# A change to a kernel

A Trainium2 kernel in raw Bass. Each change is traced through the code before it is run; then its result is given, and at the end why.

## The inputs

From the reference program:

~~~python
D_MODEL = 1024
BATCH = 1
SEQ = 128
DEPTH = 1
DEC_BATCH = 1
DEC_SEQ = 1024
PAST_LEN = 256
GRID_W = 64
MIX_WIDTH = D_MODEL
POOL_WIDTH = MIX_WIDTH // 4
POOL_WINDOWS = (2, 4, 8, 16)
N_POOL_GROUPS = len(POOL_WINDOWS)
POOL_GROUP = POOL_WIDTH // N_POOL_GROUPS
NA_WIDTH = MIX_WIDTH // 2
NA_HEAD_DIM = 64
NA_HEADS = NA_WIDTH // NA_HEAD_DIM
NA_ROWS = 8
NA_COLS = 16
Q_BLOCK = 128
DN_WIDTH = MIX_WIDTH - POOL_WIDTH - NA_WIDTH
DN_HEAD_DIM = 64
DN_HEADS = DN_WIDTH // DN_HEAD_DIM
DN_CONV = 4
DN_CHUNK = 64
N_EXPERTS = 16
N_EXPERT_GROUPS = 4
EXPERTS_PER_GROUP = N_EXPERTS // N_EXPERT_GROUPS
TOP_K = 2
D_EXPERT = 512
IN_SIZES = (POOL_WIDTH, NA_WIDTH, NA_WIDTH, NA_WIDTH, 3 * DN_WIDTH, DN_WIDTH, 2 * DN_HEADS, 2 * DN_HEADS)
IN_WIDTH = sum(IN_SIZES)
EPS = 1e-6
F32 = jnp.float32
kernel_name = 'hybrid_pool_natten_deltanet_moe_diffusion_step'
~~~

The reference program's inputs, by name, type and shape:

~~~text
x_prompt: float32 [1, 128, 1024]
x_sample: float32 [1, 1024, 1024]
cache_na_k: float32 [1, 1, 8, 256, 64]
cache_na_v: float32 [1, 1, 8, 256, 64]
state_dn: float32 [1, 1, 2, 4, 64, 64]
c: float32 [1, 1024]
c_ctx: float32 [1024]
norm1_g: float32 [1, 1024]
norm2_g: float32 [1, 1024]
w_ada: float32 [1, 1024, 6144]
b_ada: float32 [1, 6144]
w_in: float32 [1, 1024, 2832]
w_out: float32 [1, 1024, 1024]
w_pool: float32 [1, 4, 64, 64]
pool_scale: float32 [1, 256]
q_norm_g: float32 [1, 64]
k_norm_g: float32 [1, 64]
rpb: float32 [1, 8, 15, 31]
dn_conv_w: float32 [1, 4, 768]
dn_a_log: float32 [1, 2, 4]
dn_dt_bias: float32 [1, 2, 4]
dn_norm_g: float32 [1, 64]
w_router: float32 [1024, 16]
b_router: float32 [16]
w_gate: float32 [1, 16, 1024, 512]
w_up: float32 [1, 16, 1024, 512]
w_down: float32 [1, 16, 512, 1024]
~~~

## The kernel

This version passes the check below. Parts that the changes do not touch are left out, as marked.

~~~python
import concourse.bass as bass
from concourse import mybir
F32 = mybir.dt.float32
U32 = mybir.dt.uint32
F32R = mybir.dt.float32r
ALU = mybir.AluOpType
ACT = mybir.ActivationFunctionType
AX = mybir.AxisListType
P = 128
D = 1024
KD = D // P
CTX, LAT = 128, 1024
N_TOK = CTX + LAT
NT = N_TOK // P
POOL_W, NA_W, DN_W = 256, 512, 256
HEAD = 64
NA_H, DN_H = NA_W // HEAD, DN_W // HEAD
# ... lines 18 to 35 left out
UNITS = 6
# ... lines 37 to 58 left out
GROUPS = [(COL_Z, DN_W + 4 * DN_H, "zba", 0, 37880, 40056),
# ... lines 60 to 71 left out
def load_projection(sp, s, d, g):
    col, width = GROUPS[g][:2]
    src = d["w_in"][0].rearrange("(k p) n -> p k n", p=P)[:, :, col:col + width]
# ... lines 75 to 77 left out
def views(nc, s):
    base = (nc.sbuf_base + 31) // 32 * 32
    arena = nc.alloc_sbuf_tensor("arena", [P, s.WORDS], F32)
    s.arena = arena
    def view(at, *shape):
        n = 1
        for x in shape:
            n *= x
        assert at + n <= s.WORDS, (at, n)
        v = arena[:, at:at + n]
        if len(shape) == 2:
            v = v.rearrange("p (a b) -> p a b", a=shape[0])
        elif len(shape) == 3:
            v = v.rearrange("p (a b c) -> p a b c", a=shape[0], b=shape[1])
        return v
# ... lines 93 to 98 left out
    s.view = view
# ... lines 100 to 104 left out
    s.colmask, s.before, s.ones = cst("colmask"), cst("before"), cst("ones")
    s.grid16, s.token, s.over_id = cst("grid16"), cst("token"), cst("over_id")
    at = CST_W
# ... lines 108 to 136 left out
    for g, (_, width, _, _, x_at, high_at) in enumerate(GROUPS):
        s.w_whole.append(parts(f"w_whole{g}", x_at, KD, width, dtype=F32))
        s.w_low.append(parts(f"w_low{g}", x_at, KD, width))
        s.w_high.append(parts(f"w_high{g}", high_at, KD, width))
# ... lines 141 to 150 left out
    s.qk_ss = view(51188, 2 * NT * NA_H)
    s.qk_r = view(51332, 2 * NT * NA_H)
    s.kgain_row = view(51476, HEAD)
    s.kn_ctx = view(51540, NA_W)
    s.late_ring = [view(at, KD, 512) for at in (7680, 44824, 48920)]
    s.mod_late = [view(34400 + 512 * i, 512) for i in range(2)]
    s.bias = [view(21604 + 896 * i, 14, GRID) for i in range(2)]
    s.bias_mid = [view(23396 + 576 * i, 9, GRID) for i in range(2)]
    s.weights = [view(24548 + 832 * i, 832) for i in range(2)]
    s.wT = [view(26212 + 896 * i, 7 * P) for i in range(2)]
    s.at_m1, s.at_max, s.at_nm, s.at_sum, s.at_inv = [view(28004 + 4 * i, 4) for i in range(5)]
    s.o_naT = view(3072, 4, N_TOK)
    s.o_dn = view(7680, NT, DN_W)
    s.qkv_tm = view(21604, NT, 3 * DN_W)
    at = 28516
    s.a_log = view(at, 8); at += 8
    s.dt_bias = view(at, 8); at += 8
    s.a_in, s.a_abs, s.g, s.cum, s.g_rest, s.beta, s.beta_eg, s.dn_ss = [view(at + NT * 8 * i, NT, 8) for i in range(8)]
    at += 8 * NT * 8
    s.dn_sq = [view(at + 512 * i, 512) for i in range(2)]; at += 1024
    s.S_ctx = view(at, 2, 4, HEAD); at += 512
    s.S_lat = view(at, 2, 4, HEAD); at += 512
    s.fin_r = view(at, NT * DN_H); at += 36
# ... lines 174 to 179 stand in the diff
     s.Y) = [[view(at + 1024 * j + 512 * i, 512) for i in range(2)] for j in range(14)]
    at += 14 * 1024
    s.swT = [view(14656 + 512 * i, 512) for i in range(2)]
    s.sqd = [view(15680 + 512 * i, 512) for i in range(2)]
    s.sqT, s.skT, s.skbT, s.swT, s.sqd = [[v[0:HEAD, :] for v in pair] for pair in (s.sqT, s.skT, s.skbT, s.swT, s.sqd)]
    assert at <= 53120, at
    s.o_poolT = view(14656, 2, N_TOK)
    s.o_dnT = view(16960, 2, N_TOK)
    s.pool_a = view(16704, POOL_ROW)
    s.pool_b = view(17888, POOL_ROW)
    s.pool_rc = view(19072, 2, POOL_ROW)
    s.w_pool = view(47348, 2, HEAD)
    s.w_out = view(21604, KD, D)
    s.g1_row = view(31700, 2, D)
    s.xr_ring = [view(19264 + D * i, D) for i in range(2)]
    s.x1 = view(42784, NT, D)
    s.h2T_ring = [view(9984 + D * i, KD, P) for i in range(2)]
# ... lines 197 to 204 left out
    at = 52000
# ... lines 206 to 211 left out
    at = 27648
# ... lines 213 to 245 left out
def stage_modulation(nc, s, d):
    sem = s.sem
# ... lines 248 to 255 left out
    with nc.Block() as block:
        @block.sync
        def _(sp):
# ... lines 259 to 272 left out
            for t in range(NT):
                src = d["x_prompt"][0] if t == 0 else d["x_sample"][0, (t - 1) * P:t * P, :]
                sp.dma_start(s.x_all[:, t, :], src).then_inc(s.x_in[t], 16)
            sp.dma_start(d["rpb_rows"].rearrange("r (n w) -> r n w", w=RPB_W),
                         d["rpb"][0].rearrange("h r w -> (h r) w").unsqueeze(1).to_broadcast([NA_H * 15, RPB_REP, RPB_W])).then_inc(stored, 16)
            sp.wait_ge(stored, 16)
        @block.scalar
        def _(act):
# ... lines 281 to 283 left out
            for t in range(NT):
                act.wait_ge(s.x_in[t], 16)
# ... lines 286 to 322 left out
def stage_norm1(nc, s, d):
    sem = s.sem
# ... lines 325 to 328 left out
    with nc.Block() as block:
# ... lines 330 to 351 left out
        def _(dve):
            nc.vector.reciprocal(s.rstd, s.rstd).then_inc(rstd_done, 1)
# ... lines 354 to 381 left out
def stage_project(nc, s, d):
    sem = s.sem
# ... lines 384 to 388 left out
    units = []
    for g, (_, width, kind, first, _, _) in enumerate(GROUPS):
        if kind in ("dn", "pool"):
            for c in range(width // P):
                row, ctx_at, lat_at = ((s.pool_fm[:, c], POOL_CTX, POOL_LAT) if kind == "pool" else
                                       (s.qkv_fm[:, first + c], CONV_CTX, CONV_LAT))
                for at in range(0, N_TOK, THIRD):
                    outs = [(0, P, row[:, ctx_at:ctx_at + P]), (P, THIRD, row[:, lat_at:lat_at + THIRD - P])] if at == 0 else \
                        [(0, THIRD, row[:, lat_at + at - P:lat_at + at - P + THIRD])]
                    units.append((g, (c * P, P), (at, THIRD), outs))
        else:
            for i in range(NT):
                units.append((g, None, (i * P, P), [(0, width, tm_dst[kind][:, i, first:first + width])]))
    last_of = {u[0]: i for i, u in enumerate(units)}
# ... lines 403 to 411 left out
    def out_of(i):
        g, wc, (t0, n), _ = units[i]
        return s.bank[i % 4][:, 0:(n if wc else GROUPS[g][1])]
    with nc.Block() as block:
        @block.sync
        def _(sp):
# ... lines 418 to 426 left out
            sp.dma_start(d["out_v"][0, 0].rearrange("h p d -> p h d"),
                         s.v_tm[:, 0, :].rearrange("p (h d) -> p h d", h=NA_H)).then_inc(v_stored, 16)
# ... lines 429 to 437 left out
        def _(act):
# ... lines 439 to 445 left out
            for i in range(0, len(units), 2):
                act.wait_ge(product, i + 1)
                for a, b, dst in units[i][3]:
# ... lines 449 to 458 left out
        def _(dve):
# ... lines 460 to 464 left out
            for i in range(1, len(units), 2):
                dve.wait_ge(product, i + 1)
                for a, b, dst in units[i][3]:
# ... lines 468 to 489 left out
        def _(pe):
            for i, (g, wc, (t0, n), _) in enumerate(units):
                if i == 0 or units[i - 1][0] != g:
# ... lines 493 to 496 left out
                for k in range(KD):
                    for n_pass, (a, b) in enumerate(((0, 0), (0, 1), (1, 0))):
# ... lines 499 to 504 left out
def stage_heads(nc, s, d):
    sem = s.sem
# ... lines 507 to 512 left out
    with nc.Block() as block:
        @block.sync
        def _(sp):
            for i in range(2):
                rows = slice(i * P, (i + 1) * P)
                sp.dma_start(s.kc_tm[:, i, :].rearrange("p (h d) -> p h d", h=NA_H),
                             d["cache_na_k"][0, 0, :, rows, :].rearrange("h p d -> p h d")).then_inc(cache_in, 16)
                sp.dma_start(s.vc_tm[:, i, :].rearrange("p (h d) -> p h d", h=NA_H),
                             d["cache_na_v"][0, 0, :, rows, :].rearrange("h p d -> p h d")).then_inc(cache_in, 16)
            sp.dma_start(s.kgain_row, d["k_norm_g"].to_broadcast([P, HEAD])).then_inc(gain_in, 16)
            sp.wait_ge(kn_done, 1)
            sp.dma_start(d["out_k"][0, 0].rearrange("h p d -> p h d"),
                         s.kn_ctx.rearrange("p (h d) -> p h d", h=NA_H)).then_inc(kn_stored, 16)
            sp.wait_ge(kn_stored, 16)
        @block.scalar
        def _(act):
            for j, (t, w) in enumerate(tiles):
# ... lines 530 to 537 left out
            for j, (t, w) in enumerate(tiles):
# ... lines 539 to 543 left out
        def _(dve):
            for j, (t, w) in enumerate(tiles):
                dve.wait_ge(squared, j + 1)
                nc.vector.tensor_reduce(s.qk_ss[:, j * NA_H:(j + 1) * NA_H],
                                        s.sq_ring[j % 2].rearrange("p (h d) -> p h d", h=NA_H), AX.X, ALU.add).then_inc(summed, 1)
            dve.wait_ge(std_done, 1)
            nc.vector.reciprocal(s.qk_r, s.qk_r).then_inc(r_done, 1)
            dve.wait_ge(r_done, 1)
            for j, (t, w) in enumerate(tiles):
                x = tm[w][:, t, :].rearrange("p (h d) -> p h d", h=NA_H)
                r = s.qk_r[:, j * NA_H:(j + 1) * NA_H].unsqueeze(2).to_broadcast([P, NA_H, HEAD])
                nc.vector.tensor_tensor(x, x, r, ALU.mult).then_inc(scaled, 1)
                if j == 1:
                    dve.wait_ge(scaled, 2)
                    dve.wait_ge(gain_in, 16)
                    nc.vector.tensor_tensor(s.kn_ctx.rearrange("p (h d) -> p h d", h=NA_H), x,
                                            s.kgain_row.unsqueeze(1).to_broadcast([P, NA_H, HEAD]), ALU.mult).then_inc(kn_done, 1)
        @block.tensor
        def _(pe):
# ... lines 563 to 567 left out
            for j, (t, w) in enumerate(tiles):
# ... lines 569 to 583 left out
def stage_attention(nc, s, d):
    sem = s.sem
# ... lines 586 to 589 left out
    inverse, normed, mixed, mixed_read, chain = [sem("at_" + n) for n in ("inverse", "normed", "mixed", "mixed_read", "chain")]
    tiles = query_tiles()
    units = [(h, q) for h in range(NA_H) for q in range(len(tiles))]
    U, Q = len(units), len(tiles)
    def local(q):
        return 0 if tiles[q][2] is None else tiles[q][2] * GRID
    def width(q):
        return P if tiles[q][2] is None else local(q) + PAST
# ... lines 598 to 600 left out
            return [(0, P, 0, False)]
        full = [(b * P, min(P, local(q) - b * P), 1 + r0 // 2 + b, False) for b in range((n + 1) // 2)]
        return full + [(local(q) + b * P, P, b, True) for b in range(PAST // P)]
    def scores(u):
        return s.pair[u % 3]
    with nc.Block() as block:
        @block.sync
        def _(sp):
            load_late(sp, s, d, 0)
            for h in range(NA_H):
                if h >= 2:
                    sp.wait_ge(biased, Q * (h - 1))
                    sp.wait_ge(bias_ready, h - 1)
                for a in range(2):
                    src = bass.AP(tensor=d["rpb_rows"].tensor, offset=(h * 15 + 1 - a) * RPB_ROW + 15,
                                  ap=[[RPB_W - 1, GRID], [RPB_ROW, 14], [1, GRID]])
                    sp.dma_start(s.bias[h % 2][a * GRID:(a + 1) * GRID], src).then_inc(bias_in[h % 2], 16)
# ... lines 618 to 624 stand in the diff
                pool.wait_ge(chain, 3 * h + 1)
                nc.gpsimd.tensor_copy(m, b[:, 2:11, :]).then_inc(chain, 1)
                pool.wait_ge(chain, 3 * h + 2)
                nc.gpsimd.memset(m[0:GRID, 8, :], NEG)
# ... lines 629 to 634 stand in the diff
            pool.wait_ge(rows_zeroed, 16 * OVER)
        @block.scalar
        def _(act):
            def turned_out(u):
                h, q = units[u]
                n = min(len(blocks(q)), 4) * P
                act.wait_ge(turned, u + 1)
                if u >= 2:
                    act.wait_ge(mixed, u - 1)
                nc.scalar.copy(s.wT[u % 2][:, 0:n], s.pair[u % 3][:, 0:n]).then_inc(act_out, 1)
            def weigh(u):
                h, q = units[u]
                act.wait_ge(neg_max, u + 1)
                w = s.weights[u % 2][:, 0:width(q)]
                nc.scalar.activation(w, w, ACT.Exp, bias=s.at_nm[:, u % 4:u % 4 + 1],
                                     accum_out=s.at_sum[:, u % 4:u % 4 + 1]).then_inc(weighted, 1)
            def mixed_out(u):
                h, q = units[u]
                half, t = slice((h % 2) * HEAD, (h % 2 + 1) * HEAD), tiles[q][0]
                act.wait_ge(mixed, u + 1)
                nc.scalar.copy(s.o_naT[half, h // 2, t * P:(t + 1) * P], s.bank[6 + u % 2][half, 0:P]).then_inc(mixed_read, 1)
# ... lines 656 to 663 left out
        def _(dve):
            def turned_out(u):
                h, q = units[u]
# ... lines 667 to 674 left out
            def biased_max(u):
                h, q = units[u]
                t, r0, n, m0 = tiles[q]
                dve.wait_ge(scored, u + 1)
                if u >= 2:
                    dve.wait_ge(turned, u - 1)
                if q == 0:
                    dve.wait_ge(bias_ready, h + 1)
                w, L = s.weights[u % 2], local(q)
                mx, nm = s.at_max[:, u % 4:u % 4 + 1], s.at_nm[:, u % 4:u % 4 + 1]
                if n is None:
                    nc.vector.tensor_scalar(w[:, 0:P], scores(u)[:, 0:P], 1.0, None, ALU.mult, ALU.max, accum_out=mx).then_inc(biased, 1)
                else:
                    bias = s.bias_mid[h % 2] if n == 9 else s.bias[h % 2][:, m0:m0 + n, :]
                    m1 = s.at_m1[:, u % 4:u % 4 + 1]
                    nc.vector.tensor_tensor_reduce(out=w[:, 0:L], in0=scores(u)[:, 0:L],
                                                   in1=bias.rearrange("p a b -> p (a b)"), scale=1.0, scalar=NEG,
                                                   op0=ALU.add, op1=ALU.max, accum_out=m1).then_inc(part_max, 1)
                    dve.wait_ge(part_max, h * (Q - 1) + q + 1)
                    nc.vector.tensor_scalar(w[:, L:L + PAST], scores(u)[:, L:L + PAST], 1.0, m1, ALU.mult, ALU.max,
# ... lines 695 to 714 stand in the diff
        def _(pe):
            def score(u):
                h, q = units[u]
                t, r0, n, _ = tiles[q]
                half, hp = slice((h % 2) * HEAD, (h % 2 + 1) * HEAD), h // 2
                if u >= 3:
                    pe.wait_ge(act_out, u - 2)
                    pe.wait_ge(dve_out, u - 2)
                qT = s.qT[half, hp, t * P:(t + 1) * P]
                out = scores(u)
                if n is None:
                    mm = nc.tensor.matmul(out[:, 0:P], qT, s.kT[half, hp, 0:CTX], start=True, stop=True)
                else:
                    L, k0 = local(q), CTX + r0 * GRID
                    nc.tensor.matmul(out[:, 0:512], qT, s.kT[half, hp, k0:k0 + 512], start=True, stop=True)
                    if L > 512:
                        nc.tensor.matmul(out[:, 512:L], qT, s.kT[half, hp, k0 + 512:k0 + L], start=True, stop=True)
                    mm = nc.tensor.matmul(out[:, L:L + PAST], qT, s.kcT[half, hp, :], start=True, stop=True)
                mm.then_inc(scored, 1)
            def turn(u):
                h, q = units[u]
                pe.wait_ge(normed, u + 1)
                for b, (col, n, _, _) in enumerate(blocks(q)):
                    tr = nc.tensor.transpose(s.pair[u % 3][0:n, b * P:(b + 1) * P], s.weights[u % 2][:, col:col + n], s.ident)
                tr.then_inc(turned, 1)
            def mix(u):
                h, q = units[u]
                half = slice((h % 2) * HEAD, (h % 2 + 1) * HEAD)
# ... lines 743 to 747 left out
                for b, (_, n, tile, cached) in enumerate(every):
                    v = (s.vc_tm if cached else s.v_tm)[0:n, tile, h * HEAD:(h + 1) * HEAD]
                    mm = nc.tensor.matmul(s.bank[6 + u % 2][half, 0:P], v, s.wT[u % 2][0:n, b * P:(b + 1) * P],
# ... lines 751 to 763 left out
def stage_dn_prepare(nc, s, d):
    b_in, rows_stored = [[s.sem(f"{n}{i}") for i in range(2)] for n in ("late_b_in", "late_stored")]
    rows_done, rows_ready = s.sem("late_rows_done"), s.sem("late_rows_ready")
    sem = s.sem
# ... lines 768 to 777 left out
    with nc.Block() as block:
        @block.sync
        def _(sp):
            sp.dma_start(s.a_log, d["dn_a_log"].rearrange("a b c -> a (b c)").to_broadcast([P, G2])).then_inc(small_in, 16)
            sp.dma_start(s.dt_bias, d["dn_dt_bias"].rearrange("a b c -> a (b c)").to_broadcast([P, G2])).then_inc(small_in, 16)
# ... lines 783 to 787 left out
            for i, n in enumerate(LATE):
                if i >= 2:
                    sp.wait_ge(rows_stored[i % 2], 16 * (i // 2))
                sp.dma_start(s.mod_late[i % 2][0:2, :], d["b_ada"][:, n * 512:(n + 1) * 512].to_broadcast([2, 512])).then_inc(b_in[i % 2], 16)
# ... lines 792 to 799 left out
        def _(dve):
            done = [0]
            def link(ins):
                done[0] += 1
                ins.then_inc(chain, 1)
                dve.wait_ge(chain, done[0])
# ... lines 806 to 811 left out
            link(nc.vector.tensor_tensor(s.a_in, a_raw, s.dt_bias.unsqueeze(1).to_broadcast([P, NT, G2]), ALU.add))
# ... lines 813 to 818 left out
            nc.vector.tensor_tensor(s.g, s.a_in, s.a_log.unsqueeze(1).to_broadcast([P, NT, G2]), ALU.mult).then_inc(g_done, 1)
# ... lines 820 to 828 left out
            nc.vector.reciprocal(s.dn_ss, s.dn_ss).then_inc(r_done, 1)
# ... lines 830 to 832 left out
            for t in range(NT):
                qk = s.qkv_tm[:, t, 0:512].rearrange("p (h d) -> p h d", h=8)
                nc.vector.tensor_tensor(qk, qk, s.dn_ss[:, t, :].unsqueeze(2).to_broadcast([P, 8, HEAD]), ALU.mult)
# ... lines 836 to 878 left out
                    pe.wait_ge(dve_out, t - 1)
                for c in range(6):
                    bank = s.bank[2 * (t % 2) + c // 4]
                    tr = nc.tensor.transpose(bank[:, (c % 4) * P:(c % 4 + 1) * P], s.qkv_fm[:, c, tile_col(t):tile_col(t) + P], s.ident)
                tr.then_inc(turned, 1)
                if t % 4 == 3:
                    late_rows(t // 4)
            pe.wait_ge(g_done, 1)
            nc.tensor.matmul(s.bank[4][:, 0:36], s.tri_f, s.g[:, :, 0:4], start=True, stop=True)
            nc.tensor.matmul(s.bank[4][:, 36:72], s.tri_b, s.g[:, :, 4:8], start=True, stop=True)
            nc.tensor.matmul(s.bank[4][:, 72:144], s.block, s.g, start=True, stop=True).then_inc(cum_done, 1)
            for i in range(2, len(LATE)):
                late_rows(i)
def stage_dn_scan(nc, s, d):
    sem = s.sem
    both = lambda name: [sem(f"{name}_{x}") for x in "fb"]
    state_in, state_out, start = sem("state_in"), s.out_sem["state_out"], sem("dn_start")
# ... lines 896 to 902 stand in the diff
    tile_of = lambda n, r: 0 if n == 0 else (n if r == 0 else NT - n)
    dirs = (0, 1)
    level = (s.level_f, s.level_b)
    strict = (s.strict_f, s.strict_b)
    tri = (s.tri_f, s.tri_b)
    W = 4 * P
    def heads(v, n=P):
        return v.rearrange("p (h a) -> p h a", h=4)
    def over_heads(m):
        return m.unsqueeze(1).to_broadcast([P, 4, P])
    def chunk_order(r):
        return (0, 1) if r == 0 else (1, 0)
    def end_col(r, c):
        return c * HEAD + (HEAD - 1 if r == 0 else 0)
    with nc.Block() as block:
        @block.sync
        def _(sp):
            for r in dirs:
                sp.dma_start(s.S_lat[0:HEAD, r], d["state_dn"][0, 0, r].rearrange("h k v -> k h v")).then_inc(state_in, 16)
            for c in range(2):
                sp.dma_start(s.pool_rc[:, c], d["pool_counts"][:, c]).then_inc(counts_in[c], 16)
            for r in dirs:
                sp.wait_ge(s_ready[r], 2)
                sp.dma_start(d["out_state"][0, 0, r].rearrange("h k v -> k h v"), s.S_ctx[0:HEAD, r]).then_inc(state_out, 16)
            sp.wait_ge(state_out, 32)
        @block.gpsimd
        def _(pool):
            linked = [0]
            def link(ins):
                linked[0] += 1
                ins.then_inc(pool_chain, 1)
                pool.wait_ge(pool_chain, linked[0])
# ... lines 935 to 948 left out
            for n in range(NT):
                for r in dirs:
# ... lines 951 to 953 left out
                    k = heads(s.qkv_tm[:, t, 256:512])
                    v = heads(s.qkv_tm[:, t, 512:768])
                    col = lambda x: x[:, t, r * 4:r * 4 + 4].unsqueeze(2).to_broadcast([P, 4, HEAD])
                    nc.gpsimd.tensor_tensor(heads(s.kb[r]), k, col(s.beta), ALU.mult).then_inc(kb_ready[r], 1)
                    if n >= 1:
                        pool.wait_ge(step_done[r], 2 * n)
                    nc.gpsimd.tensor_tensor(heads(s.vb[r]), v, col(s.beta), ALU.mult)
                    nc.gpsimd.tensor_tensor(heads(s.kg[r]), k, col(s.beta_eg), ALU.mult)
                    nc.gpsimd.tensor_tensor(heads(s.kd[r]), k, col(s.g_rest), ALU.mult).then_inc(kv_ready[r], 1)
# ... lines 963 to 967 left out
        def _(act):
            for n in range(NT):
                for r in dirs:
# ... lines 971 to 976 left out
                for r in dirs:
# ... lines 978 to 981 left out
                    if n >= 1:
                        act.wait_ge(s_ready[r], 2 * n)
                    nc.scalar.activation(s.eb[r], b[3], ACT.Exp).then_inc(decay[r], 1)
                for r in dirs:
                    act.wait_ge(l_turned[r], n + 1)
                    nc.scalar.copy(s.LT[r], s.bank[4 * r + 1]).then_inc(lt_ready[r], 1)
                for m in range(1, 7):
                    for r in dirs:
                        act.wait_ge(x_turned[r], 6 * n + m)
                        nc.scalar.copy(s.Z[r], s.bank[4 * r + 3]).then_inc(z_ready[r], 1)
                for r in dirs:
# ... lines 993 to 997 left out
        def _(dve):
            done = [0]
            def link(ins):
                done[0] += 1
                ins.then_inc(chain, 1)
                dve.wait_ge(chain, done[0])
            nc.vector.memset(s.o_dn, 0.0)
            nc.vector.memset(s.S_ctx, 0.0).then_inc(start, 1)
            dve.wait_ge(start, 1)
            for n in range(NT):
                for r in dirs:
# ... lines 1009 to 1012 left out
                    gc = s.cum[:, t, r * 4:r * 4 + 4].unsqueeze(2).to_broadcast([P, 4, P])
                    link(nc.vector.tensor_tensor(heads(s.pos[r]), heads(b[3]), gc, ALU.subtract))
                    link(nc.vector.tensor_scalar(s.neg[r], s.pos[r], 0.0, None, ALU.min))
                    nc.vector.tensor_scalar(s.pos[r], s.pos[r], 0.0, None, ALU.max).then_inc(diff[r], 1)
                for r in dirs:
# ... lines 1018 to 1020 left out
                    link(nc.vector.tensor_tensor(heads(s.dec[r]), heads(s.dec[r]), over_heads(strict[r]), ALU.mult))
                    nc.vector.tensor_tensor(s.L[r], b[0], s.dec[r], ALU.mult).then_inc(l_ready[r], 1)
                    dve.wait_ge(l_ready[r], n + 1)
                    link(nc.vector.tensor_tensor(heads(s.X[r]), heads(s.L[r]), over_heads(level[r][:, 0, :]), ALU.mult))
                    nc.vector.scalar_tensor_tensor(heads(s.X[r]), heads(s.X[r]), -1.0, over_heads(s.ident), ALU.mult, ALU.add).then_inc(x_ready[r], 1)
                for r in dirs:
                    b = s.bank[4 * r:4 * r + 4]
                    link(nc.vector.tensor_tensor(heads(s.decT[r]), heads(s.decT[r]), over_heads(tri[r]), ALU.mult))
                    nc.vector.tensor_tensor(s.attT[r], b[2], s.decT[r], ALU.mult)
                    dve.wait_ge(decay[r], 2 * n + 2)
                    if n >= 1:
                        dve.wait_ge(step_done[r], 2 * n)
                    nc.vector.tensor_tensor(s.sqd[r], s.sqT[r], s.eb[r][0:HEAD, :], ALU.mult).then_inc(qd_ready[r], 1)
                for m in range(1, 6):
                    for r in dirs:
                        b = s.bank[4 * r:4 * r + 4]
                        dve.wait_ge(y_done[r], 5 * n + m)
                        nc.vector.tensor_tensor(heads(s.Y[r]), heads(b[0]), over_heads(level[r][:, m, :]), ALU.mult).then_inc(y_ready[r], 1)
                    for r in dirs:
                        b = s.bank[4 * r:4 * r + 4]
                        dve.wait_ge(dx[r], 5 * n + m)
                        nc.vector.tensor_tensor(s.X[r], s.X[r], b[1], ALU.subtract).then_inc(x_ready[r], 1)
                for r in dirs:
                    if n == 1 and r == 0:
# ... lines 1045 to 1053 stand in the diff
                        nc.vector.tensor_tensor(s.vn[r][rows], s.su[r][rows], b[0][rows, 0:4 * HEAD], ALU.subtract).then_inc(v_ready[r], 1)
                    for r in dirs:
                        t = tile_of(n, r)
# ... lines 1057 to 1066 stand in the diff
                        dve.wait_ge(o_ready[r], 2 * n + j + 1)
        @block.tensor
        def _(pe):
            for n in range(NT):
                for r in dirs:
                    t, b = tile_of(n, r), s.bank[4 * r:4 * r + 4]
                    pe.wait_ge(kb_ready[r], n + 1)
                    if n == 0 and r == 0:
                        pe.wait_ge(start, 1)
                    if n >= 1:
                        pe.wait_ge(o_ready[r], 2 * n)
                        pe.wait_ge(s_ready[r], 2 * n)
                    for h in range(4):
                        cols = slice(h * P, (h + 1) * P)
                        nc.tensor.transpose(b[0][0:HEAD, cols], s.qkv_tm[:, t, h * HEAD:(h + 1) * HEAD], s.ident)
                        nc.tensor.transpose(b[1][0:HEAD, cols], s.qkv_tm[:, t, 256 + h * HEAD:256 + (h + 1) * HEAD], s.ident)
                        tr = nc.tensor.transpose(b[2][0:HEAD, cols], s.kb[r][:, h * HEAD:(h + 1) * HEAD], s.ident)
                    tr.then_inc(turned[r], 1)
                    for h in range(4):
                        g = s.g[:, t, r * 4 + h:r * 4 + h + 1].to_broadcast([P, P])
                        mm = nc.tensor.matmul(b[3][:, h * P:(h + 1) * P], g, tri[r], start=True, stop=True)
                    mm.then_inc(spread[r], 1)
                for r in dirs:
# ... lines 1090 to 1097 left out
                for r in dirs:
# ... lines 1099 to 1111 left out
                for m in range(1, 6):
                    for r in dirs:
# ... lines 1114 to 1120 left out
                        mm.then_inc(y_done[r], 1)
                    for r in dirs:
                        b = s.bank[4 * r:4 * r + 4]
                        pe.wait_ge(z_ready[r], 6 * n + m)
                        pe.wait_ge(y_ready[r], 5 * n + m)
# ... lines 1126 to 1128 left out
                        mm.then_inc(dx[r], 1)
                for r in dirs:
                    turn_x(r, 6)
                for r in dirs:
# ... lines 1133 to 1140 left out
                for j in range(2):
                    for r in dirs:
                        c = chunk_order(r)[j]
                        rows, b = slice(c * HEAD, (c + 1) * HEAD), s.bank[4 * r:4 * r + 4]
                        S = (s.S_ctx if n == 0 else s.S_lat)[0:HEAD, r]
# ... lines 1146 to 1149 left out
                        pe.wait_ge(s_ready[r], 2 * n + j) if 2 * n + j else None
                        for h in range(4):
                            hd = slice(h * HEAD, (h + 1) * HEAD)
                            mm = nc.tensor.matmul(b[0][rows, hd], heads(s.swT[r])[0:HEAD, h, rows], S[:, h, :], start=True, stop=True)
                        mm.then_inc(ws_done[r], 1)
                    for r in dirs:
                        c = chunk_order(r)[j]
                        rows, b = slice(c * HEAD, (c + 1) * HEAD), s.bank[4 * r:4 * r + 4]
                        S = (s.S_ctx if n == 0 else s.S_lat)[0:HEAD, r]
                        pe.wait_ge(v_ready[r], 2 * n + j + 1)
                        if j == 0:
                            pe.wait_ge(qd_ready[r], n + 1)
                        else:
                            pe.wait_ge(o_ready[r], 2 * n + 1)
                        for h in range(4):
                            hd = slice(h * HEAD, (h + 1) * HEAD)
                            nc.tensor.matmul(b[2][rows, hd], heads(s.sqd[r])[0:HEAD, h, rows], S[:, h, :], start=True, stop=True)
                            nc.tensor.matmul(b[1][rows, hd], heads(s.attT[r])[rows, h, rows], s.vn[r][rows, hd], start=True, stop=True)
                            mm = nc.tensor.matmul(b[3][0:HEAD, hd], s.kd[r][rows, hd], s.vn[r][rows, hd], start=True, stop=True)
                        mm.then_inc(step_done[r], 1)
def stage_output(nc, s, d):
    sem = s.sem
# ... lines 1172 to 1178 stand in the diff
    h_turned, h_act, h_dve, logits_done = sem("h2_turned"), sem("h2_act_out"), sem("h2_dve_out"), sem("logits_done")
    o4 = s.o_dn.rearrange("p t (h d) -> p (t h) d", h=DN_H)
    sq4 = s.big_a.rearrange("p (t d) -> p t d", d=HEAD)
    spans = [(POOL_CTX, 0, CTX), (POOL_LAT, CTX, 512), (POOL_LAT + 512, CTX + 512, 512)]
    maps = [(c, span) for c in range(2) for span in spans]
    mix = [s.o_poolT[:, c] for c in range(2)] + [s.o_naT[:, c] for c in range(4)] + [s.o_dnT[:, c] for c in range(2)]
    EARLY = 6
    with nc.Block() as block:
        @block.sync
        def _(sp):
            for g in range(4):
                sp.dma_start(s.w_pool[HEAD * (g % 2):HEAD * (g % 2 + 1), g // 2, :], d["w_pool"][0, g]).then_inc(wp_in, 16)
# ... lines 1191 to 1197 stand in the diff
                sp.wait_ge(h_ready, t + 1)
                sp.dma_start(d["h2_rows"][t * P:(t + 1) * P, :], s.h2_ring[t % 2]).then_inc(h_stored[t % 2], 16)
            for t in range(NT):
                if t >= 2:
                    sp.wait_ge(added, t - 1)
                src = d["x_prompt"][0] if t == 0 else d["x_sample"][0, (t - 1) * P:t * P, :]
                sp.dma_start(s.xr_ring[t % 2], src).then_inc(x_in[t % 2], 16)
                if t == 1:
                    sp.wait_ge(finished, 1)
                    for c in range(2):
                        sp.dma_start(s.b2_row[:, c, :], d["mod_rows"][c:c + 1, 3 * D:4 * D].to_broadcast([P, D])).then_inc(rows_in, 16)
                        sp.dma_start(s.a2_row[:, c, :], d["mod_rows"][c:c + 1, 4 * D:5 * D].to_broadcast([P, D])).then_inc(rows_in, 16)
                    sp.dma_start(s.n2_row, d["norm2_g"].to_broadcast([P, D])).then_inc(rows_in, 16)
                    sp.dma_start(s.w_router, d["w_router"].rearrange("(k p) e -> p k e", p=P)).then_inc(rows_in, 16)
                    sp.wait_ge(zero_set, 1)
                    sp.dma_start(d["slot_token"].rearrange("(p a) b -> p (a b)", p=P), s.zero_slots).then_inc(zeroed, 16)
                if t >= 3:
# ... lines 1215 to 1221 left out
        def _(act):
# ... lines 1223 to 1226 left out
            for i, (c, (_, t0, n)) in enumerate(maps):
# ... lines 1228 to 1233 left out
                nc.scalar.copy(s.h2T_ring[t % 2][:, 0:4], s.bank[5].rearrange("p (a b) -> p a b", a=4)).then_inc(h_act, 1)
            for t in range(NT):
                if t >= 1:
                    h2_out(t - 1)
                act.wait_ge(added, t + 1)
                nc.scalar.activation(s.junk2, s.x1[:, t, :], ACT.Square, accum_out=s.ss[:, t:t + 1]).then_inc(n2_squared, 1)
                act.wait_ge(n2_squared, t + 1)
                nc.scalar.activation(s.rstd[:, t:t + 1], s.ss[:, t:t + 1], ACT.Sqrt, bias=s.epsc, scale=1.0 / D).then_inc(n2_std, 1)
            h2_out(NT - 1)
        @block.tensor
        def _(pe):
            def turn(t):
                if t >= 1:
                    pe.wait_ge(dn_out, t)
                for c in range(2):
                    tr = nc.tensor.transpose(s.bank[4][:, c * P:(c + 1) * P], s.o_dn[:, t, c * P:(c + 1) * P], s.ident)
# ... lines 1250 to 1255 stand in the diff
                return mm
            def early(t):
                if t >= 2:
                    pe.wait_ge(gated, t - 1)
                products(t, range(EARLY))
            def turn_h2(t):
                pe.wait_ge(h_ready, t + 1)
                if t >= 1:
                    pe.wait_ge(h_act, t)
                    pe.wait_ge(h_dve, t)
                for k in range(KD):
                    tr = nc.tensor.transpose(s.bank[5 + k // 4][:, (k % 4) * P:(k % 4 + 1) * P],
                                             s.h2_ring[t % 2][:, k * P:(k + 1) * P], s.ident)
                tr.then_inc(h_turned, 1)
            def logits(t):
                pe.wait_ge(h_act, t + 1)
                pe.wait_ge(h_dve, t + 1)
                if t == 0:
                    pe.wait_ge(rows_in, 96)
                for k in range(KD):
                    mm = nc.tensor.matmul(s.bank[7][:, t * N_EXP:(t + 1) * N_EXP], s.h2T_ring[t % 2][:, k, :],
                                          s.w_router[:, k, :], start=(k == 0), stop=(k == KD - 1))
                mm.then_inc(logits_done, 1)
            pe.wait_ge(wp_in, 64)
            for i, (c, (at, _, n)) in enumerate(maps):
                for half in range(2):
# ... lines 1282 to 1288 stand in the diff
            turn(0)
            for t in range(NT):
                if t + 1 < NT:
                    early(t + 1)
                    turn(t + 1)
                pe.wait_ge(dn_out, t + 1)
                products(t, range(EARLY, KD)).then_inc(product, 1)
                if t >= 1:
                    turn_h2(t - 1)
                if t >= 2:
                    logits(t - 2)
            logits(NT - 2)
            turn_h2(NT - 1)
            logits(NT - 1)
        @block.vector
        def _(dve):
            dve.wait_ge(squared, 1)
            nc.vector.tensor_reduce(s.fin_r, sq4, AX.X, ALU.add).then_inc(summed, 1)
            dve.wait_ge(std_done, 1)
            nc.vector.reciprocal(s.fin_r, s.fin_r).then_inc(chain, 1)
            dve.wait_ge(chain, 1)
            nc.vector.tensor_tensor(o4, o4, s.fin_r.unsqueeze(2).to_broadcast([P, NT * DN_H, HEAD]), ALU.mult).then_inc(chain, 1)
            dve.wait_ge(chain, 2)
            dve.wait_ge(gain_in, 16)
            nc.vector.tensor_tensor(o4, o4, s.dn_gain.unsqueeze(1).to_broadcast([P, NT * DN_H, HEAD]), ALU.mult).then_inc(chain, 1)
# ... lines 1314 to 1322 left out
            def norm(t):
                c = min(t, 1)
                dve.wait_ge(n2_std, t + 1)
                nc.vector.reciprocal(s.rstd[:, t:t + 1], s.rstd[:, t:t + 1]).then_inc(n2_rstd, 1)
# ... lines 1327 to 1345 left out
            dve.wait_ge(g_in, 32)
            for t in range(NT):
# ... lines 1348 to 1354 left out
                dve.wait_ge(x_in[t % 2], 16 * (t // 2 + 1))
# ... lines 1356 to 1360 left out
def stage_route(nc, s, d):
    sem = s.sem
# ... lines 1363 to 1366 left out
    with nc.Block() as block:
        @block.sync
        def _(sp):
            sp.dma_start(s.b_router, d["b_router"].rearrange("(a e) -> a e", a=1).to_broadcast([P, N_EXP])).then_inc(b_in, 16)
            for i in range(2):
                cols = slice(5 * D + i * 512, 5 * D + (i + 1) * 512)
                sp.dma_start(s.g2_ring[i], d["w_ada"][0].rearrange("(k p) n -> p k n", p=P)[:, :, cols]).then_inc(g2_in, 16)
                sp.dma_start(s.mod_late[i][0:2, :], d["b_ada"][:, cols].to_broadcast([2, 512])).then_inc(b_in2, 16)
# ... lines 1375 to 1406 left out
        def _(dve):
            done = [0]
            def link(ins):
                done[0] += 1
                ins.then_inc(chain, 1)
                dve.wait_ge(chain, done[0])
            def tt(out, a, b, op):
                link(nc.vector.tensor_tensor(out, a, b, op))
            def rank4(rank, x, tmp):
                link(nc.vector.memset(rank, 0.0))
                n = x.shape[1]
                for j in range(4):
                    if j > 0:
                        tt(tmp[:, :, 0:j], x[:, :, 0:j], x[:, :, j:j + 1].to_broadcast([P, n, j]), ALU.is_lt)
                        tt(rank[:, :, 0:j], rank[:, :, 0:j], tmp[:, :, 0:j], ALU.add)
                    if j < 3:
                        tt(tmp[:, :, j + 1:4], x[:, :, j + 1:4], x[:, :, j:j + 1].to_broadcast([P, n, 3 - j]), ALU.is_le)
# ... lines 1424 to 1428 left out
            tt(t16(R["sel"]), t16(R["score"]), s.b_router.unsqueeze(1).to_broadcast([P, NT, N_EXP]), ALU.add)
# ... lines 1430 to 1435 left out
            link(nc.vector.tensor_tensor(g4(R["mask"]), g4(R["mask"]), R["gmask"].unsqueeze(2).to_broadcast([P, 36, 4]), ALU.mult))
# ... lines 1437 to 1439 left out
            link(nc.vector.reciprocal(R["wsum"], R["wsum"]))
            tt(t16(R["weight"]), t16(R["weight"]), R["wsum"].unsqueeze(2).to_broadcast([P, NT, N_EXP]), ALU.mult)
# ... lines 1442 to 1458 left out
            tt(t16(R["tmp"]), t16(R["tmp"]), R["o16"].unsqueeze(1).to_broadcast([P, NT, N_EXP]), ALU.mult)
            tt(R["slot"], R["slot"], R["tmp"], ALU.add)
            tt(t16(R["slot"]), t16(R["slot"]), s.grid16.unsqueeze(1).to_broadcast([P, NT, N_EXP]), ALU.add)
# ... lines 1462 to 1469 left out
            tt(t16(R["tmp"]), t16(R["slot"]), R["hi"].unsqueeze(2).to_broadcast([P, NT, N_EXP]), ALU.is_equal)
# ... lines 1471 to 1476 left out
            link(nc.vector.tensor_tensor(wide, R["cum"].unsqueeze(1).to_broadcast([P, OVER, N_EXP]),
                                         s.over_id.unsqueeze(2).to_broadcast([P, OVER, N_EXP]), ALU.is_le))
# ... lines 1479 to 1486 left out
def unit_source(d, j):
    e, half = j // UNITS, (j % UNITS) // 2 % 2
    kind = ("w_gate", "w_up", "w_gate", "w_up", "w_down", "w_down")[j % UNITS]
    if kind == "w_down":
        half = j % 2
    src = d[kind][0, e].rearrange("(k p) n -> p k n", p=P)
    k = src.shape[1] // 2
    return src[:, half * k:(half + 1) * k, :]
# ... lines 1495 to 1497 left out
def stage_experts(nc, s, d):
    sem = s.sem
# ... lines 1500 to 1518 left out
    with nc.Block() as block:
# ... lines 1520 to 1625 left out
        def _(pe):
# ... lines 1627 to 1654 left out
            def down(e):
                j = UNITS * e + 4
                pe.wait_ge(low_done, j + 2)
                for i in range(2):
# ... lines 1659 to 1664 left out
                    for f in range(FB):
# ... lines 1666 to 1668 left out
                        for half in range(2):
                            cols = slice(half * 512, (half + 1) * 512)
                            mm = three(s.bank[2 * i + half], (s.hid_high[:, f, rows], s.hid_low[:, f, rows]),
# ... lines 1672 to 1684 left out
def stage_further(nc, s, d):
# ... lines 1686 to 1690 left out
    sem = s.sem
    idx_in, w_in, rows_in, turned, out = sem("fu_idx"), sem("fu_w"), sem("fu_rows"), sem("fu_turned"), sem("fu_out")
    gate_up, silu_done, hid_ready, down, y_ready, stored = [sem("fu_" + n) for n in ("gate_up", "silu", "hid", "down", "y", "stored")]
    counted = [idx_in, w_in, turned, out, gate_up, silu_done, hid_ready, down, y_ready, stored]
    with nc.If(n_over > 0):
        with nc.Fori(0, OVER) as o:
            with nc.Block() as block:
                @block.sync
                def _(sp):
# ... lines 1700 to 1702 left out
                    for j, kind in enumerate(kinds):
                        src = d[kind][0].rearrange("e (k p) n -> p (e k) n", p=P)
                        k = src.shape[1] // N_EXP
                        sp.dma_start(Wv[j], src[:, bass.ds(e * k, k), :]).then_inc(w_in, 16)
                    sp.wait_ge(y_ready, 4)
# ... lines 1708 to 1716 left out
                def _(pe):
# ... lines 1718 to 1722 left out
                    pe.wait_ge(w_in, 48)
# ... lines 1724 to 1730 left out
                    for half in range(2):
                        for f in range(FB):
                            mm = nc.tensor.matmul(s.bank[6 + half], s.hid[0][:, f, 0:P], Wv[2][:, f, half * 512:(half + 1) * 512],
# ... lines 1734 to 1736 left out
                def _(act):
                    act.wait_ge(turned, 1)
                    for half in range(2):
                        nc.scalar.copy(s.hgT[0][:, 4 * half:4 * half + 4, 0:P], s.bank[half].rearrange("p (a b) -> p a b", a=4)).then_inc(out, 1)
# ... lines 1741 to 1744 left out
                def _(dve):
# ... lines 1746 to 1749 left out
                    for half in range(2):
                        nc.vector.tensor_copy(s.y_ring[0][:, half * 512:(half + 1) * 512], s.bank[6 + half]).then_inc(y_ready, 2)
# ... lines 1752 to 1755 left out
def stage_combine(nc, s, d):
    sem = s.sem
    g_in, in_hi, in_lo = sem("g2_in"), [sem(f"y_hi{i}") for i in range(3)], [sem(f"y_lo{i}") for i in range(3)]
    weighted, summed, gated, ready, stored = sem("y_weighted"), sem("y_summed"), sem("y_gated"), sem("y_ready"), s.out_sem["y_out"]
    with nc.Block() as block:
        @block.sync
        def _(sp):
            for c in range(2):
                sp.dma_start(s.g2_row[:, c, :], d["mod_rows"][c:c + 1, 5 * D:6 * D].to_broadcast([P, D])).then_inc(g_in, 16)
# ... lines 1765 to 1784 left out
        def _(dve):
            dve.wait_ge(g_in, 32)
# ... lines 1787 to 1828 left out
def pool_counts():
    import numpy as np
    out = np.ones((P, 2, POOL_ROW), np.float32)
    for g, win in enumerate((2, 4, 8, 16)):
        for at, n in ((POOL_CTX, CTX), (POOL_LAT, LAT)):
# ... lines 1834 to 1839 left out
IN_SHAPES = {
    "x_prompt": (1, CTX, D), "x_sample": (1, LAT, D), "cache_na_k": (1, 1, NA_H, PAST, HEAD),
    "cache_na_v": (1, 1, NA_H, PAST, HEAD), "state_dn": (1, 1, 2, DN_H, HEAD, HEAD), "c": (1, D), "c_ctx": (D,),
    "norm1_g": (1, D), "norm2_g": (1, D), "w_ada": (1, D, 6 * D), "b_ada": (1, 6 * D), "w_in": (1, D, IN_W),
    "w_out": (1, D, D), "w_pool": (1, 4, HEAD, HEAD), "pool_scale": (1, POOL_W), "q_norm_g": (1, HEAD),
# ... lines 1845 to 1848 left out
def declare(nc, inputs):
# ... lines 1850 to 1859 left out
    outs = [("out_y_prompt", (1, CTX, D)), ("out_y_sample", (1, LAT, D)), ("out_k", (1, 1, NA_H, CTX, HEAD)),
            ("out_v", (1, 1, NA_H, CTX, HEAD)), ("out_state", (1, 1, 2, DN_H, HEAD, HEAD))]
    for name, shape in outs:
        d[name] = nc.dram_tensor(name, shape, F32, kind="ExternalOutput").ap()
    d["rpb_rows"] = nc.dram_tensor("rpb_rows", (NA_H * 15, RPB_ROW), F32).ap()
# ... lines 1865 to 1870 left out
    s.x_in = [nc.alloc_semaphore(f"x_in{i}") for i in range(NT)]
# ... lines 1872 to 1883 left out
    def sem(name):
        held.append(nc.alloc_semaphore(name))
        return held[-1]
    s.sem = sem
# ... lines 1888 to 1899 left out
~~~

## The check

Each version is built for the chip and then run in the instruction-level simulator with its race detector on. The run must end, and the outputs must be finite and agree with the reference within bounds. A version can fail by a data race, a semaphore race, a deadlock, NaN or inf, wrong values, a read of memory that it has not written, or a refusal by the build. The simulator fills memory that was never written with NaN and refuses most reads of bytes that still belong to an earlier tile. The race detector takes semaphore waits and drains, with what follows from them, as order. Queue order serves between TensorE's matmuls and transposes, except in the row-tile case below; on another engine it does not order a compute instruction's write after an earlier compute instruction's read, whatever the distance. It also counts as data races, when nothing orders them, two engines on one PSUM bank and 32-partition quadrant, reads included; two matmuls from different row tiles of one tiling mode into one bank and quadrant; and two Pool instructions in which different Q7 cores both read or both write the same 16 partitions, the cores being counted from each operand's start partition. A wait on an engine's compute instruction covers its earlier compute instructions. Most reads of SBUF or PSUM bytes last written under another tensor's name are refused, padding included.

## Change 1, to the kernel above

~~~diff
--- before.py
+++ after.py
@@ -174,6 +174,7 @@
     s.dn_gain = view(at, HEAD); at += 64
     s.kb, s.vb, s.kg, s.kd, s.su, s.vn = [[view(at + 512 * j + 256 * i, 256) for i in range(2)] for j in range(6)]
     at += 6 * 512
+    s.S_decayed = view(at, 2, 4, HEAD); at += 512
     assert at <= 35428, at
     at = 37876
     (s.sqT, s.skT, s.skbT, s.pos, s.neg, s.dec, s.decT, s.eb, s.L, s.LT, s.attT, s.X, s.Z,
@@ -618,7 +619,7 @@
         @block.gpsimd
         def _(pool):
             nc.gpsimd.memset(s.zero_rows, 0.0).then_inc(zero_set, 1)
-            for h in range(NA_H):
+            def biases(h):
                 b, m = s.bias[h % 2], s.bias_mid[h % 2]
                 pool.wait_ge(bias_in[h % 2], 32 * (h // 2 + 1))
                 nc.gpsimd.tensor_tensor(b, b, s.colmask.unsqueeze(1).to_broadcast([P, 14, GRID]), ALU.add).then_inc(chain, 1)
@@ -629,6 +630,14 @@
                 nc.gpsimd.memset(m[GRID:P, 0, :], NEG).then_inc(chain, 1)
                 pool.wait_ge(chain, 3 * h + 3)
                 nc.gpsimd.nop().then_inc(bias_ready, 1)
+            biases(0)
+            biases(1)
+            for u, (h, q) in enumerate(units):
+                w = s.weights[u % 2][:, 0:width(q)]
+                pool.wait_ge(inverse, u + 1)
+                nc.gpsimd.tensor_scalar(w, w, s.at_inv[:, u % 4:u % 4 + 1], None, ALU.mult).then_inc(normed, 1)
+                if q == Q - 1 and h + 2 < NA_H:
+                    biases(h + 2)
             pool.wait_ge(zero_set, 1)
             for i in range(OVER):
                 pool.dma_start(d["slot_rows"][(N_EXP * CAP) + i * P:(N_EXP * CAP) + (i + 1) * P, :], s.zero_rows).then_inc(rows_zeroed, 16)
@@ -695,20 +704,16 @@
                                             accum_out=mx).then_inc(biased, 1)
                 dve.wait_ge(biased, u + 1)
                 nc.vector.tensor_scalar(nm, mx, -1.0, None, ALU.mult).then_inc(neg_max, 1)
-            def normalise(u):
-                w = s.weights[u % 2][:, 0:width(units[u][1])]
-                inv = s.at_inv[:, u % 4:u % 4 + 1]
+            def invert(u):
                 dve.wait_ge(weighted, u + 1)
-                nc.vector.reciprocal(inv, s.at_sum[:, u % 4:u % 4 + 1]).then_inc(inverse, 1)
-                dve.wait_ge(inverse, u + 1)
-                nc.vector.tensor_scalar(w, w, inv, None, ALU.mult).then_inc(normed, 1)
+                nc.vector.reciprocal(s.at_inv[:, u % 4:u % 4 + 1], s.at_sum[:, u % 4:u % 4 + 1]).then_inc(inverse, 1)
             biased_max(0)
             biased_max(1)
-            normalise(0)
+            invert(0)
             for u in range(U):
                 turned_out(u)
                 if u + 1 < U:
-                    normalise(u + 1)
+                    invert(u + 1)
                 if u + 2 < U:
                     biased_max(u + 2)
         @block.tensor
@@ -896,7 +901,7 @@
     kb_ready, kv_ready, turned, cast, kbt = both("kb_ready"), both("kv_ready"), both("sc_turned"), both("qk_cast"), both("kbt")
     spread, diff, decay, gram, gram_out = both("spread"), both("diff"), both("decay"), both("gram"), both("gram_out")
     l_ready, l_turned, lt_ready, x_ready, x_turned, z_ready = [both(n) for n in ("l_ready", "l_turned", "lt_ready", "x_ready", "x_turned", "z_ready")]
-    y_done, y_ready, dx = both("y_done"), both("y_ready"), both("dx")
+    y_done, y_ready, dx, decayed = both("y_done"), both("y_ready"), both("dx"), both("s_decayed")
     wu_done, wu_ready, qd_ready = both("wu_done"), both("wu_ready"), both("qd_ready")
     ws_done, v_ready, step_done, s_ready, o_ready = both("ws_done"), both("v_ready"), both("step_done"), both("s_ready"), both("o_ready")
     chain, pool_chain, counts_in = sem("scan_chain"), sem("windows_chain"), [sem(f"counts_in{c}") for c in range(2)]
@@ -1045,9 +1050,14 @@
                         dve.wait_ge(state_in, 32)
                 for j in range(2):
                     for r in dirs:
+                        S = (s.S_ctx if n == 0 else s.S_lat)[0:HEAD, r]
+                        gl = heads(s.eb[r])[0:HEAD, :, end_col(r, chunk_order(r)[j])].unsqueeze(2).to_broadcast([HEAD, 4, HEAD])
+                        if 2 * n + j:
+                            dve.wait_ge(s_ready[r], 2 * n + j)
+                        nc.vector.tensor_tensor(s.S_decayed[0:HEAD, r], S, gl, ALU.mult).then_inc(decayed[r], 1)
+                    for r in dirs:
                         c = chunk_order(r)[j]
                         rows, b = slice(c * HEAD, (c + 1) * HEAD), s.bank[4 * r:4 * r + 4]
-                        S = (s.S_ctx if n == 0 else s.S_lat)[0:HEAD, r]
                         if j == 0:
                             dve.wait_ge(wu_ready[r], n + 1)
                         dve.wait_ge(ws_done[r], 2 * n + j + 1)
@@ -1057,10 +1067,9 @@
                         c = chunk_order(r)[j]
                         rows, b = slice(c * HEAD, (c + 1) * HEAD), s.bank[4 * r:4 * r + 4]
                         S = (s.S_ctx if n == 0 else s.S_lat)[0:HEAD, r]
-                        gl = heads(s.eb[r])[0:HEAD, :, end_col(r, c)].unsqueeze(2).to_broadcast([HEAD, 4, HEAD])
                         dve.wait_ge(step_done[r], 2 * n + j + 1)
-                        link(nc.vector.tensor_tensor(S, S, gl, ALU.mult))
-                        nc.vector.tensor_tensor(S, S, b[3][0:HEAD, 0:4 * HEAD].rearrange("p (h v) -> p h v", h=4), ALU.add).then_inc(s_ready[r], 1)
+                        dve.wait_ge(decayed[r], 2 * n + j + 1)
+                        nc.vector.tensor_tensor(S, s.S_decayed[0:HEAD, r], b[3][0:HEAD, 0:4 * HEAD].rearrange("p (h v) -> p h v", h=4), ALU.add).then_inc(s_ready[r], 1)
                         o = s.o_dn[rows, t, :]
                         link(nc.vector.tensor_tensor(o, o, b[2][rows, 0:4 * HEAD], ALU.add))
                         nc.vector.tensor_tensor(o, o, b[1][rows, 0:4 * HEAD], ALU.add).then_inc(o_ready[r], 1)
@@ -1172,7 +1181,7 @@
     wp_in, mapped, pool_out = sem("w_pool_in"), sem("pool_mapped"), sem("pool_out")
     gain_in, squared, summed, std_done, chain, z_done = [sem("fin_" + n) for n in ("gain", "sq", "sum", "std", "chain", "z")]
     finished, turned, dn_out = sem("dn_finished"), sem("mix_turned"), sem("mix_out")
-    w_in, g_in, x_in = sem("w_out_in"), sem("g1_in"), [sem(f"xr_in{i}") for i in range(2)]
+    w_in, g_in, x_in = [sem(f"w_out_in{i}") for i in range(2)], sem("g1_in"), [sem(f"xr_in{i}") for i in range(2)]
     product, gated, added = sem("out_product"), sem("out_gated"), sem("out_added")
     rows_in, n2_squared, n2_std, n2_rstd, a_done, h_half, h_ready = [sem("n2_" + n) for n in ("in", "sq", "std", "rstd", "a", "half", "ready")]
     h_stored, zero_set, zeroed = [sem(f"h2_stored{i}") for i in range(2)], sem("zero_set"), sem("slots_zeroed")
@@ -1191,7 +1200,7 @@
             sp.dma_start(s.dn_gain, d["dn_norm_g"].to_broadcast([P, HEAD])).then_inc(gain_in, 16)
             wv = d["w_out"][0].rearrange("(k p) n -> p k n", p=P)
             for half in range(2):
-                sp.dma_start(s.w_out[:, :, half * 512:(half + 1) * 512], wv[:, :, half * 512:(half + 1) * 512]).then_inc(w_in, 16)
+                sp.dma_start(s.w_out[:, :, half * 512:(half + 1) * 512], wv[:, :, half * 512:(half + 1) * 512]).then_inc(w_in[half], 16)
             for c in range(2):
                 sp.dma_start(s.g1_row[:, c, :], d["mod_rows"][c:c + 1, 2 * D:3 * D].to_broadcast([P, D])).then_inc(g_in, 16)
             def store_h2(t):
@@ -1250,6 +1259,8 @@
                 tr.then_inc(turned, 1)
             def products(t, chunks):
                 for half in range(2):
+                    if t == 0:
+                        pe.wait_ge(w_in[half], 16)
                     for k in chunks:
                         mm = nc.tensor.matmul(s.bank[2 * (t % 2) + half], mix[k][:, t * P:(t + 1) * P],
                                               s.w_out[:, k, half * 512:(half + 1) * 512], start=(k == 0), stop=(k == KD - 1))
@@ -1282,7 +1293,6 @@
                     rows = slice(half * HEAD, (half + 1) * HEAD)
                     mm = nc.tensor.matmul(s.bank[i][rows, 0:n], s.w_pool[rows, c, :], s.pool_fm[rows, c, at:at + n], start=True, stop=True)
                 mm.then_inc(mapped, 1)
-            pe.wait_ge(w_in, 32)
             pe.wait_ge(pool_out, len(maps))
             early(0)
             pe.wait_ge(finished, 1)
~~~

### Trace

1. Hunks, in order.
   - `views`: a new view `S_decayed`, 512 words, after the `kb`..`vn` pairs.
   - `stage_attention`, Pool: the bias loop becomes `biases(h)`. It is called for 0 and 1, then at each head's end, around a per-unit `tensor_scalar` on `s.weights` that increments `normed`.
   - `stage_attention`, DVE: `normalise` becomes `invert`, with only the reciprocal left.
   - `stage_dn_scan`: a new semaphore pair `decayed`. The decay product moves before the `vn` subtraction and writes `S_decayed`; the final add reads it.
   - `stage_output`: `w_in` becomes two semaphores, and PE waits per half inside `products`.

2. Place of `S_decayed`. From 28516: two times 8 gives 28532, 576 gives 29108, 1024 gives 30132, two times 512 gives 31156, 36 and 64 give 31256, 3072 gives 34328, and 512 gives 34840. The assertion `at <= 35428` holds. The view overlaps `mod_late[0]` at 34400 to 34912. That buffer is used in `stage_dn_prepare`, before the scan, and again in `stage_route`, whose DMA writes it afresh. `stage_dn_scan` prints no use of `mod_late`. `g1_row` ends at 33748. The final drain of the late-row stores is in left-out lines of the prepare stage, so nothing printed speaks against the overlap. `S_decayed` and `mod_late` are both views of the one `arena`, so the owner name does not change between them.

3. Pool product, data into it. For u=0, Pool waits `inverse` ≥ 1. That is incremented by the DVE reciprocal, which follows `dve.wait_ge(weighted, u + 1)`, so the Exp's writes to `w` and `at_sum` are covered. The operands are SBUF float32 with a [P,1] scalar from SBUF; there is no PSUM operand, which GpSimd could not reach. Width is 128 or up to 832, within the `weights` view. PE then waits `normed` ≥ u+1 before its transposes, so that consumer is ordered.

4. Can `weights[u%2]` be overwritten too soon? `biased_max(u+2)` waits `turned` ≥ u+1. PE increments `turned` for u after waiting on Pool's `normed`, so both Pool's write and PE's read are finished. At u=2 the count is `turned` ≥ 1, which names unit 0 exactly.

5. Is `at_inv` reused while Pool still reads it? `invert(4)` rewrites column 0. It waits `weighted` ≥ 5, which needs `neg_max` ≥ 5, issued in `biased_max(4)` after `turned` ≥ 3. Three turned units imply `normed` ≥ 3, so Pool's unit 0 is complete. The same chain orders the two DVE writes to that column, which replaces the dropped self-wait on `inverse`. `at_sum` is likewise rewritten by Exp only after `neg_max` 5, a later DVE instruction than `invert(0)`.

6. Does moving biases behind units close a cycle? Pool enters `biases(2)` after unit Q-1 and waits `bias_in[0]` ≥ 64. SP issues that load after `biased` ≥ Q and `bias_ready` ≥ 1. The first holds, since unit Q-1 was already inverted; the second came from `biases(0)`. Meanwhile DVE may need unit Q of head 1, which waits `bias_ready` ≥ 2, already given by `biases(1)`. In the middle, for h=3, `biases(5)` needs `biased` ≥ 4Q and `bias_ready` ≥ 4, both passed. The last call is `biases(7)` after head 5; heads 6 and 7 call none. Pool delays `normed` for two DMAs, and SP does not wait on `normed` or `turned`, so there is no cycle.

7. `biases(h+2)` overwrites `bias_mid[h%2]`, which DVE read in head h. The DMA behind `bias_in` was issued after `biased` ≥ Q(h+1), and a wait on a DVE instruction covers its earlier ones. That write is ordered. `chain` values remain 3h+1..3h+3, because calls come in order 0, 1, 2 and so on.

8. Q7 cores. `memset(m[GRID:P, 0, :], NEG)` starts at partition 64, so its core 0 writes partitions 64-79, which core 4 writes in the new `tensor_scalar`. The Trainium skill's GPSIMD page warns that consecutive Pool instructions are no barrier between cores. Here `pool.wait_ge(chain, 3 * h + 3)` stands after that memset and before the next product. In the other direction, the product begins at partition 0, as do the next `tensor_tensor`, copy and first memset, so core k keeps the same partitions. The start-64 memset comes after `chain` ≥ 3h+2, a wait on a later Pool instruction, which covers the product.

9. Scan, n=0, j=0: no `s_ready` wait. `S_ctx` was zeroed and `dve.wait_ge(start, 1)` passed. `eb` was waited through `decay[r]` ≥ 2n+2 for both r in the `sqd` loop. `S_decayed[0:HEAD, r]` is written whole before its add, which waits `decayed[r]` ≥ 1. For j=1, `s_ready` ≥ 1 orders both the new read of S after its write and the overwrite of `S_decayed` after the previous add's read. For n=1, j=0, `s_ready` ≥ 2 and `state_in` ≥ 32 precede the reading of `S_lat`. For n=8, j=1, the wait is 17 and `decayed` reaches 18. Counts agree.

10. Who else touches S and `eb`? PE reads S in the `swT` and `sqd` products; the add overwrites S only after `step_done` ≥ 2n+j+1, which follows both on PE. The decay read no longer waits on `step_done`, but it only reads S, and PE also only reads. ACT rewrites `eb[r]` after `s_ready` ≥ 2n, whose increments come after the decay read on DVE. The add takes one PSUM operand, `b[3]`, after `step_done`; both tensors start at partition 0. The chunk index `chunk_order(r)[j]` in `gl` equals the old `c`.

11. The removed `link` for S: its Python counter drops increment and wait together, so later `chain` values stay consistent. The ordering it gave is replaced by the `decayed` wait. The arithmetic is unchanged: S times gl, plus `b[3]`.

12. Output. `early(0)` calls `products(0, range(6))`: half 0 waits `w_in[0]` ≥ 16 and reads columns 0-511; half 1 waits `w_in[1]` ≥ 16 and reads 512-1023. Each DMA adds 16 to its own semaphore, so neither wait can be met by the other. PE passes both before any t ≥ 1 product. The dropped wait on 32 guarded only these weights; `wp_in` and `pool_out` still guard the map matmuls and banks. SP issues the loads without waiting on PE.

13. Semaphores rise by three. The printed `held.append` does not show the freeing, so the total cannot be formed.

14. Forecast: a pass. The riskiest new access is Pool's in-place product on `weights`, between Exp and PE's transposes; it is closed by `pool.wait_ge(inverse, u + 1)` before and the PE wait on `normed` after, with `turned` guarding reuse. Residual doubt lies in left-out lines around `mod_late` and the semaphores.

Verdict before the run: it passes the check (chance of passing: 88 in 100).

### Result

The version passed the check.

## Why change 1 passed

A near version failed with a data race:

~~~text
RaceCondition: Single-core race (core 0)
WRITE(arena) without proper synchronization with prior op WRITE(arena) which is DVE instruction #1190, but this WRITE is only synchronized with DVE instructions through #1189. The current op is SDMA packets on HWDGE queue of SP (qSPDynamicHW) engines 0,1,2,3,4,5,6,7,8,9,10,11,12,13,14,15 (#96 on engine 0).
Prior Instruction I-12179 : DVE TensorReduce wait:S[fin_sq]>=1 out=[dt.float32@arena_set+31668:[[53208, 128], [1, 36]]] in=[dt.float32@arena_set+37876:[[53208, 128], [64, 36], [1, 64]]] op=AluOpType.add axis=AxisListType.X  update:S[fin_sum]++1
[cut]
~~~

From that version to this one:

~~~diff
--- before.py
+++ after.py
@@ -171,9 +171,9 @@
     s.S_ctx = view(at, 2, 4, HEAD); at += 512
     s.S_lat = view(at, 2, 4, HEAD); at += 512
-    s.S_decayed = view(at, 2, 4, HEAD); at += 512
     s.fin_r = view(at, NT * DN_H); at += 36
     s.dn_gain = view(at, HEAD); at += 64
     s.kb, s.vb, s.kg, s.kd, s.su, s.vn = [[view(at + 512 * j + 256 * i, 256) for i in range(2)] for j in range(6)]
     at += 6 * 512
+    s.S_decayed = view(at, 2, 4, HEAD); at += 512
     assert at <= 35428, at
     at = 37876
~~~

The tight spot is where `S_decayed` lands in `views`. In the passing version it follows the `kb`..`vn` pairs, so `s.fin_r` and `s.dn_gain` keep their addresses: from 28516 the sum reaches 31156 after `S_lat`, so `fin_r` is 31156 to 31192 and `dn_gain` 31192 to 31256. `s.g1_row = view(31700, 2, D)` covers 31700 to 33748, clear of both. `S_decayed` itself is 34328 to 34840, inside `assert at <= 35428`.

In the near version the 512 words stood before `fin_r`, moving it to 31668 to 31704; the message prints exactly `arena_set+31668` with 36 elements. That overlaps `g1_row` by four words, and `dn_gain` at 31704 to 31768 would lie wholly inside it. The message names the DVE `TensorReduce` that writes `fin_r`, and a later write on SP's DMA queue; its target is cut, but of the loads that SP issues in `stage_output` before `sp.wait_ge(finished, 1)`, only those of `g1_row` touch words of `fin_r`. In the printed lines SP issues that load with no wait on DVE.

The deciding rule, from the code: views of one arena are bare offsets, and `assert at <= 35428` bounds only the end of the running sum, not overlap with fixed views such as `g1_row`. That unordered writes to the same bytes fail comes from the message.

On a chip. No chip run of this version is shown, and a pass in the simulator leaves that open.

The trace in hindsight. The forecast was right. Step 2 decided it: it added up the running offsets to 34840 and set `g1_row`'s end, 33748, beside them. It never compared `fin_r` and `dn_gain` with `g1_row`'s start at 31700, the boundary the near version crossed, though its sum (31156, then 31256) contains the answer. Steps 2 and 13 rested on left-out lines: the drain of the late-row stores and the freeing of semaphores. The pass settles both for this check: the overlap of `S_decayed` with `mod_late[0]` raised nothing, and the three extra semaphores fit. It also agrees with steps 6 and 8, on cycles and Q7 cores, in the simulator only.

To carry over. When a view is inserted into a running-offset layout, recompute every view after it and compare each with fixed-address views live at the same time; an assertion on the final offset does not show such an overlap.
